# A change to a kernel

A Trainium2 kernel in Tile for eight cores. Each change is traced through the code before it is run; then its result is given, and at the end why.

## The inputs

From the reference program:

~~~python
D_MODEL = 1024
BATCH = 1
SEQ = 512
DEPTH = 2
N_MIXERS = 2
N_HEADS = 16
A_LATENT = 128
A_VHEAD = 64
IDX_HEADS = 8
IDX_DIM = 64
TOPK_MAX = 256
Q_BLOCK = 128
B_KV_HEADS = 2
B_HEAD_DIM = 64
WINDOW = 128
D_FF = ((8 * D_MODEL + 3 * 256 - 1) // (3 * 256)) * 256
REL_BUCKETS = 32
REL_MAX_DIST = 128
EPS = 1e-6
A_SIZES = [N_HEADS * A_LATENT, A_LATENT, IDX_HEADS * IDX_DIM, IDX_DIM, IDX_HEADS]
A_IN = sum(A_SIZES)
B_SIZES = [N_HEADS * B_HEAD_DIM, B_KV_HEADS * B_HEAD_DIM, B_KV_HEADS * B_HEAD_DIM]
B_IN = sum(B_SIZES)
N_A_LAYERS = (DEPTH + 1) // 2
N_B_LAYERS = DEPTH // 2
kernel_name = "hybrid_dsa_swa_sink_t5bias_swiglu"
_drawn_inputs = setup_float32
def setup_float32(seed: int = 0) -> dict:
    key = jax.random.key(0)
    ks = jax.random.split(key, 20)
    f = jnp.float32
    def w(k, shape, fan_in):
        return jax.random.normal(k, shape, f) * (fan_in ** -0.5)
    def gain(k, shape):
        return 1.0 + 0.02 * jax.random.normal(k, shape, f)
    return {
        "x": jax.random.normal(ks[0], (BATCH, SEQ, D_MODEL), f),
        "rel_bias": 0.5 * jax.random.normal(ks[1], (REL_BUCKETS, N_HEADS), f),
        "attn_norm": gain(ks[2], (DEPTH, D_MODEL)),
        "ffn_norm": gain(ks[3], (DEPTH, D_MODEL)),
        "final_norm": gain(ks[4], (D_MODEL,)),
        "a_w_in": w(ks[5], (N_A_LAYERS, D_MODEL, A_IN), D_MODEL),
        "a_latent_norm": gain(ks[6], (N_A_LAYERS, A_LATENT)),
        "a_w_uv": w(ks[7], (N_A_LAYERS, N_HEADS, A_LATENT, A_VHEAD), A_LATENT),
        "a_w_out": w(ks[8], (N_A_LAYERS, N_HEADS * A_VHEAD, D_MODEL), N_HEADS * A_VHEAD),
        "b_w_in": w(ks[9], (N_B_LAYERS, D_MODEL, B_IN), D_MODEL),
        "b_b_in": 0.02 * jax.random.normal(ks[10], (N_B_LAYERS, B_IN), f),
        "b_sinks": 0.5 * jax.random.normal(ks[11], (N_B_LAYERS, N_HEADS), f),
        "b_w_out": w(ks[12], (N_B_LAYERS, N_HEADS * B_HEAD_DIM, D_MODEL), N_HEADS * B_HEAD_DIM),
        "b_b_out": 0.02 * jax.random.normal(ks[13], (N_B_LAYERS, D_MODEL), f),
        "ffn_w_gate_up": w(ks[14], (DEPTH, D_MODEL, 2 * D_FF), D_MODEL),
        "ffn_w_down": w(ks[15], (DEPTH, D_FF, D_MODEL), D_FF),
    }
def setup_float32(seed=0):
    import zlib
    import numpy as np
    out = dict(_drawn_inputs(seed))
    spreads = {}
    factors = {'ffn_norm': 2.842,
     'final_norm': 8.289,
     'a_latent_norm': 6.796,
     'b_b_in': 21.914,
     'b_sinks': 31.51,
     'b_b_out': 18.451}
    for name, (base, spread) in spreads.items():
        noise = np.random.default_rng([zlib.crc32(name.encode()), seed]).standard_normal(out[name].shape)
        drawn = base * np.exp(spread * noise) if base else spread * noise
        out[name] = __import__('jax').numpy.asarray(drawn.astype(out[name].dtype))
    for name, factor in factors.items():
        out[name] = (out[name] * factor).astype(out[name].dtype)
    return out
def setup_inputs():
    return {k: jnp.asarray(v).astype(jnp.bfloat16) for k, v in setup_float32(0).items()}
~~~

## The kernel

This version passes the check below.

~~~python
import ml_dtypes
import numpy as np
import concourse.bass as bass
from concourse import mybir
G8 = [list(range(8))]
BF = mybir.dt.bfloat16
F32 = mybir.dt.float32
AF = mybir.ActivationFunctionType
ALU = mybir.AluOpType
AX = mybir.AxisListType
NEG = -1e30
DFF_C = 352
EPS = 1e-6
ALL = ("core_a", "core_b", "hbm")
def input_shard_spec():
    return {
        "rel_bias": (None, ALL),
        "a_w_uv": (None, ALL, None, None),
        "a_w_out": (None, ALL, None),
        "b_sinks": (None, ALL),
        "b_w_out": (None, ALL, None),
        "ffn_w_down": (None, ALL, None),
    }
def _bucket(n):
    n = np.maximum(n, 0)
    nf = np.maximum(n, 16).astype(np.float32)
    large = 16 + (np.log(nf / np.float32(16)) / np.float32(np.log(8.0)) * np.float32(16)).astype(np.int32)
    large = np.minimum(large, 31)
    return np.where(n < 16, n, large)
def _consts():
    c = {}
    p = np.arange(128)
    eye = np.eye(128, dtype=np.float32)
    c["eyes"] = np.concatenate([eye, eye[127 - (8 * (p % 16) + p // 16)].T], axis=1).astype(ml_dtypes.bfloat16)
    z = np.zeros((128, 16 + 128), np.float32)
    z[p, p % 16] = 1.0
    z[2 * ((p % 64) // 16) + p // 64, 16 + p] = 1.0
    c["sel"] = z
    for name, m, w0, blocks in (("cm1", 48, 128, {1: 0}), ("cm2", 64, 256, {2: 0, 3: 1})):
        cm = np.full((8, m, w0), NEG, np.float32)
        for core in range(8):
            for blk, x in blocks.items():
                w = 64 * (blk + 1)
                for hf in range(2):
                    for t in range(16):
                        tok = 128 * blk + 8 * t + core
                        s = hf * w + np.arange(w)
                        s = s // 128 * 128 + 8 * (s % 16) + s % 128 // 16
                        cm[core, 16 * (hf * 2 + x) + t, :w] = np.where(s <= tok, -1e-25 * s, NEG)
        c[name] = cm
    oh = np.zeros((33, 768), np.float32)
    x = np.arange(384)
    rel = 255 - x
    b = _bucket(rel)
    oh[b, x] = 1.0
    oh[31, :384] -= 1.0
    oh[32, :384] = (rel < 0)
    oh[b, 384 + x] += 1.0
    oh[32, 384:] = (rel < 0) | (rel >= 128)
    c["oh"] = oh.astype(ml_dtypes.bfloat16)
    return c
class Plan:
    LAT = 0.16
    def __init__(self, slots):
        self.eng = {}
        self.done = {}
        self.slots = {k: [0.0] * n for k, n in slots.items()}
        self.run_list = []
        self.fill = None
        self.slack = 0.02
    def add(self, gen, at=0.0, prio=None, first=None):
        self.run_list.append([gen, first, at, prio or (lambda: (0, 0))])
    def _start(self, rq):
        t = rq["at"]
        for d in rq["deps"]:
            if isinstance(d, str):
                if d not in self.done:
                    return None
                d = self.done[d]
            t = max(t, d)
        ready = t
        for tag in set(rq["alloc"]):
            n = rq["alloc"].count(tag)
            s = sorted(v for v in self.slots[tag] if v is not None)
            if len(s) < n:
                return None
            t = max(t, s[n - 1])
        for e in rq["eng"]:
            t = max(t, self.eng.get(e, 0.0))
        rq["pick"] = None
        if rq["alt"]:
            rq["pick"] = min((max(t, self.eng.get(e, 0.0)) + d + rq["bias"].get(e, 0.0), e) for e, d in rq["alt"].items())[1]
            t = max(t, self.eng.get(rq["pick"], 0.0))
        return t, ready
    def _step(self, item, token):
        try:
            item[1] = item[0].send(token)
            item[1]["at"] = item[2]
        except StopIteration:
            self.run_list.remove(item)
    def go(self):
        for it in list(self.run_list):
            if it[1] is None:
                self._step(it, None)
            else:
                it[1]["at"] = it[2]
        while self.run_list:
            cands = []
            for it in self.run_list:
                s = self._start(it[1])
                if s is not None:
                    cands.append((s[0], s[1], it))
            lim = min(c[0] for c in cands) + self.slack
            t, _, it = min((c for c in cands if c[0] <= lim), key=lambda c: (c[2][3](), c[0], c[1]))
            rq = it[1]
            end = t
            if rq["pick"]:
                rq["eng"] = {rq["pick"]: rq["alt"][rq["pick"]]}
            if "PE" in rq["eng"] and self.fill:
                self.fill(t - self.eng.get("PE", 0.0))
            for e, d in rq["eng"].items():
                self.eng[e] = t + d
                end = max(end, t + d)
            if rq["dma"]:
                end = max(t + 0.55, self.eng.get("dma", 0.0)) + rq["dma"]
                self.eng["dma"] = end
                end += 0.3
            for tag in rq["alloc"]:
                s = self.slots[tag]
                k = min((v, k) for k, v in enumerate(s) if v is not None)[1]
                s[k] = None
                rq["held"].append((tag, k))
            for h in rq["free"]:
                for tag, k in h:
                    self.slots[tag][k] = end + self.LAT
            token = end + self.LAT
            if rq["sets"]:
                self.done[rq["sets"]] = token
            self._step(it, token)
def rq(eng, deps=(), alloc=(), held=None, free=(), sets=None, dma=0.0, alt=None, bias=None):
    return dict(eng=eng, deps=deps, alloc=list(alloc), held=[] if held is None else held, free=free, sets=sets, dma=dma, alt=alt, bias=bias or {})
def mm(n, cols=128):
    return n * max(0.035, 0.062 * cols / 128)
def act(cols):
    return (cols + 130) / 1200.0
def dve(cols):
    return (cols + 65) / 960.0
def kernel(tc, ins, outs):
    nc = tc.nc
    ins = {k: v[:] for k, v in ins.items()}
    pid = nc.partition_id()
    C = _consts()
    d_eyes = nc.inline_tensor(C["eyes"], name="c_eyes")
    d_sel = nc.inline_tensor(C["sel"], name="c_sel")
    d_cm1 = nc.inline_tensor(C["cm1"], name="c_cm1")
    d_cm2 = nc.inline_tensor(C["cm2"], name="c_cm2")
    d_oh = nc.inline_tensor(C["oh"], name="c_oh")
    line = nc.dram_tensor("bias_line", [2, 768], BF)
    with tc.sbuf_pool(name="w", bufs=1) as wp, tc.sbuf_pool(name="s", bufs=1) as sp, \
            tc.psum_pool(name="pbig", bufs=1) as pbig, tc.psum_pool(name="pfl", bufs=1) as pfl, tc.manual_schedule():
        def big(slot, shape, dt=F32):
            if isinstance(slot, tuple):
                slot = slot[1]
            return pbig.tile(shape, dt, name=f"big{slot}", tag=f"b{slot}")
        zf = sp.tile([128, 512], BF, name="zf")
        nc.vector.memset(zf[:], 0.0)
        flt = pfl.tile([128, 512], F32, name="flt")
        def keep_warm(n):
            for _ in range(n):
                nc.tensor.matmul(flt[:], lhsT=zf[:, 0:128], rhs=zf[:], start=True, stop=True)
        fpool = tc.sbuf_pool(name="f", bufs=1)
        fp = fpool.__enter__()
        nc.scalar.preload_act_table_set("natural_log_exp_and_others")
        kvh = pid // 4
        xrow = fp.tile([64, 1024], BF, name="xrow")
        xv = ins["x"][0].rearrange("(j r) d -> r j d", r=8)
        eyes = sp.tile([128, 256], BF, name="eyes")
        vec = fp.tile([16, 128], BF, name="vec")
        win = ins["a_w_in"][0].rearrange("(k p) f -> p k f", p=128)
        w_ki = fp.tile([128, 8, 72], BF, name="w_ki")
        w_qi = [fp.tile([128, 2, 640], BF, name=f"w_qi{c}") for c in range(4)]
        rbx = fp.tile([33, 2], BF, name="rbx")
        oh = fp.tile([33, 768], BF, name="oh")
        self_ = sp.tile([128, 144], F32, name="self")
        latg = fp.tile([64, 128], BF, name="latg")
        cm1 = sp.tile([48, 128], F32, name="cm1")
        cm2 = sp.tile([64, 256], F32, name="cm2")
        w_q = wp.tile([128, 8, 256], BF, name="w_q")
        def load_qi(e, c):
            e.dma_start(out=w_qi[c][:], in_=win[:, 2 * c:2 * c + 2, 2048:2688])
        nc.gpsimd.dma_start(out=vec[:], in_=ins["attn_norm"].rearrange("l (k p) -> (l k) p", p=128))
        nc.gpsimd.dma_start(out=rbx[0:32, :], in_=ins["rel_bias"])
        nc.gpsimd.dma_start(out=oh[:], in_=d_oh[:])
        nc.scalar.dma_start(out=eyes[:], in_=d_eyes[:])
        nc.scalar.dma_start(out=w_ki[:], in_=win[:, :, 2688:2760])
        nc.sync.dma_start(out=xrow[:], in_=xv[bass.ds(pid, 1)].rearrange("o j d -> (o j) d"))
        load_qi(nc.sync, 0)
        load_qi(nc.sync, 1)
        load_qi(nc.sync, 2)
        load_qi(nc.sync, 3)
        nc.gpsimd.dma_start(out=self_[:], in_=d_sel[:])
        nc.gpsimd.dma_start(out=latg[:], in_=ins["a_latent_norm"].to_broadcast([64, 128]))
        ident = eyes[:, 0:128]
        anti = eyes[:, 128:256]
        nc.vector.memset(rbx[32:33, :], NEG)
        ones = sp.tile([128, 128], BF, name="ones")
        nc.vector.memset(ones[:], 1.0)
        epsc = sp.tile([128, 1], F32, name="epsc")
        nc.vector.memset(epsc[:], EPS)
        vec2 = sp.tile([35, 128], BF, name="vec2")
        w_uv = wp.tile([128, 2, 64], BF, name="w_uv")
        w_ao = wp.tile([128, 1024], BF, name="w_ao")
        w_bq = wp.tile([128, 8, 128], BF, name="w_bq")
        w_bkv = wp.tile([128, 8, 128], BF, name="w_bkv")
        sinkb = sp.tile([128, 2], BF, name="sinkb")
        w_bo = wp.tile([128, 1024], BF, name="w_bo")
        w_gu = [wp.tile([128, 8, 2, 384], BF, name=f"w_gu{l}") for l in range(2)]
        w_dn = [wp.tile([128, 3, 1024], BF, name=f"w_dn{l}") for l in range(2)]
        bwin = ins["b_w_in"][0].rearrange("(k p) f -> p k f", p=128)
        kx = sp.tile([128, 8, 64], F32, name="kx")
        kvx = sp.tile([128, 4, 128], BF, name="kvx")
        kvtx = sp.tile([128, 8, 64], BF, name="kvtx")
        hx = sp.tile([128, 8, 8, 64], BF, name="hx")
        mx1 = sp.tile([128, 3, 128], BF, name="mx1")
        mx2 = sp.tile([128, 4, 256], BF, name="mx2")
        rsx = [[sp.tile([128, 8, 8, 16], BF, name=f"rsx{s}_{b}") for b in range(4)] for s in range(4)]
        agx = [[sp.tile([128, 8, 8, 16], BF, name=f"agx{s}_{b}") for b in range(4)] for s in range(3)]
        ox = sp.tile([128, 4, 1024], BF, name="ox")
        outsx = [kx[:], kvx[:], kvtx[:], hx[:], mx1[:], mx2[:], ox[:]] + [t[:] for r in rsx for t in r] + [t[:] for r in agx for t in r]
        NS = 6 + 16 + 12 + 4
        with tc.collective(replica_groups=G8, shared_outs=outsx, sems=NS) as cc:
            slot = [0]
            def send(dst, src, acq=None, **kw):
                s = cc.sems[slot[0]]
                slot[0] += 1
                inc = cc.remote_dma_broadcast_einops(dst, src, remote_sem=s, **kw)
                cc.wait_inc(s, inc, acquire=[dst if acq is None else acq])
            qbd = fp.tile([128, 3, 2, 4, 16], F32, name="qbd")
            nc.vector.memset(qbd[:], 0.0)
            selw = fp.tile([128, 3, 208], F32, name="selw")
            nc.vector.memset(selw[:], 0.0)
            nc.gpsimd.memset(vec2[:], 0.0)
            for l in range(2):
                nc.gpsimd.memset(w_gu[l][:, :, :, 352:384], 0.0)
            keep_warm(7)
            gps = big(2, [128, 16], BF)
            nc.tensor.transpose(gps[:], vec[:], ident[0:16, 0:16])
            gA = sp.tile([128, 16], F32, name="gA")
            nc.vector.tensor_copy(gA[:], gps[:])
            xps = [big(i, [128, 4, 64], BF) for i in range(2)]
            for k in range(8):
                nc.tensor.transpose(xps[k // 4][:, k % 4, :], xrow[:, 128 * k:128 * k + 128], ident[0:64, 0:64])
            keep_warm(1)
            xg0 = fp.tile([128, 8, 64], F32, name="xg0")
            sq0 = fp.tile([128, 8, 64], BF, name="sq0")
            hh = fp.tile([128, 8, 64], BF, name="hh")
            hl = fp.tile([128, 8, 64], BF, name="hl")
            x0 = fp.tile([128, 8, 64], F32, name="x0")
            hv = [slice(0, 4), slice(4, 8)]
            for i in range(2):
                nc.scalar.activation(sq0[:, hv[i]], xps[i][:], AF.Square)
                nc.vector.tensor_tensor(out=xg0[:, hv[i]], in0=xps[i][:], in1=gA[:, hv[i]].unsqueeze(2).to_broadcast([128, 4, 64]), op=ALU.mult)
            rs0 = fp.tile([128, 64], F32, name="rs0")
            for i in range(2):
                nc.scalar.copy(hh[:, hv[i]], xg0[:, hv[i]])
                nc.vector.tensor_tensor(out=hl[:, hv[i]], in0=xg0[:, hv[i]], in1=hh[:, hv[i]], op=ALU.subtract)
            sm0 = big(2, [128, 512])
            ss0 = sm0[:, 0:64]
            for k in range(8):
                nc.tensor.matmul(ss0, lhsT=ones[:], rhs=sq0[:, k, :], start=(k == 0), stop=(k == 7))
            def rstd(out, ss, d):
                nc.scalar.activation(out, ss, AF.Ln, scale=1.0 / d, bias=epsc[0:ss.shape[0], 0:1])
                nc.scalar.activation(out, out, AF.Exp, scale=-0.5)
            rstd(rs0[:], ss0, 1024)
            kps = big(3, [72, 64])
            keep_warm(1)
            for i, h in enumerate((hh, hl)):
                for k in range(8):
                    nc.tensor.matmul(kps[:], lhsT=w_ki[:, k, :], rhs=h[:, k, :], start=(k == 0 and i == 0), stop=(k == 7 and i == 1))
            ki = fp.tile([128, 64], F32, name="ki")
            wT = fp.tile([8, 48], F32, name="wT")
            nc.vector.tensor_tensor(out=ki[0:64, :], in0=kps[0:64, :], in1=rs0[0:64, :], op=ALU.mult)
            gki = nc.vector.tensor_tensor(out=ki[64:128, :], in0=kps[0:64, :], in1=rs0[0:64, :], op=ALU.mult)
            send(kx[:], ki[:], repeat="R p f -> S p R f")
            h0 = fp.tile([128, 8, 64], BF, name="h0")
            gh0 = nc.vector.tensor_tensor(out=h0[:], in0=xg0[:], in1=rs0[:].unsqueeze(1).to_broadcast([128, 8, 64]), op=ALU.mult)
            send(hx[:], h0[:], repeat="R p k t -> S p R k t")
            nc.scalar.copy(wT[:], kps[64:72, 16:64])
            for i in range(2):
                nc.scalar.copy(x0[:, hv[i]], xps[i][:])
            nc.sync.dma_start(out=cm1[:], in_=d_cm1[bass.ds(pid, 1)].rearrange("o p f -> (o p) f"))
            def after(dma, g):
                tc.add_manual_dep(dma.ins, g.ins.name, mybir.DependencyInfo(mybir.DependencyClass.Sync, mybir.DependencyReason.DATA), reason="order the loads")
            after(nc.sync.dma_start(out=w_q[:], in_=win[:, :, bass.ds(pid * 256, 256)]), gh0)
            nc.sync.dma_start(out=cm2[:], in_=d_cm2[bass.ds(pid, 1)].rearrange("o p f -> (o p) f"))
            qps = [big(4, [128, 48])[:], big(2, [128, 48])[:], big(5, [128, 48])[:], big(6, [128, 48])[:]]
            for c in (0, 1, 2, 3):
                for i, h in enumerate((hh, hl)):
                    for k in range(2):
                        st, en = (c == 0 and k == 0 and i == 0), (c == 3 and k == 1 and i == 1)
                        for f in range(4):
                            nc.tensor.matmul(qps[f], lhsT=w_qi[c][:, k, 128 + 128 * f:256 + 128 * f], rhs=h[:, 2 * c + k, 16:64], start=st, stop=en)
                if c == 2:
                    wps2 = big(3, [128, 3, 16])
                    nc.tensor.matmul(wps2[:].rearrange("p g t -> p (g t)"), lhsT=self_[0:8, 16:144], rhs=wT[:], start=True, stop=True)
                    wtmp = fp.tile([128, 3, 16], F32, name="wtmp")
                    nc.vector.tensor_tensor(out=wtmp[:], in0=wps2[:], in1=self_[:, 0:16].unsqueeze(1).to_broadcast([128, 3, 16]), op=ALU.mult)
                    nc.gpsimd.tensor_copy(selw[:, :, 96:112], wtmp[:])
                if c < 2:
                    keep_warm(1)
            for f in range(4):
                for par in range(2):
                    pp = slice(64 * par, 64 * par + 64)
                    e = nc.vector.tensor_copy if f < 2 else nc.scalar.copy
                    e(qbd[pp, :, par, f, :], qps[f][pp, :].rearrange("p (g t) -> p g t", g=3))
            cps = big(4, [64, 128])
            for k in range(8):
                nc.tensor.matmul(cps[:], lhsT=h0[:, k, :], rhs=w_qi[k // 2][:, k % 2, 0:128], start=(k == 0), stop=(k == 7))
            lsb = fp.tile([2, 768], BF, name="lsb")
            lps = [big(v, [2, 384]) for v in range(2)]
            for v in range(2):
                nc.tensor.matmul(lps[v][:], lhsT=rbx[:], rhs=oh[:, 384 * v:384 * v + 384], start=True, stop=True)
            nc.scalar.copy(lsb[:, 0:384], lps[0][:])
            nc.scalar.copy(lsb[:, 384:768], lps[1][:])
            nc.sync.dma_start(out=line[:], in_=lsb[:])
            hk = sp.tile([128, 2, 2, 256], BF, name="hk")
            hank = [hk[:, 0], hk[:, 1]]
            for v in range(2):
                base = line[0:1, 384 * v:384 * v + 256]
                nc.sync.dma_start(out=hk[:, v], in_=bass.AP(base.tensor, base.offset, [[1, 128], [768, 2], [1, 256]]))
            sc1 = sp.tile([48, 128], F32, name="sc1")
            sc2 = sp.tile([64, 256], F32, name="sc2")
            rw = [fp.tile([128, 128 * (g + 2)], F32, name=f"rw{g}") for g in range(3)]
            fin = [None, None]
            def dots(bk, g, c0, n, eng):
                dps = big(bk, [128, 512])
                nb = n // 128
                nc.tensor.matmul(dps[:, 0:n].rearrange("p (b r t) -> p b r t", r=8, t=16), lhsT=qbd[:, g].rearrange("p a j t -> p (a j t)"),
                                 rhs=kx[:].rearrange("p r (b t) -> p b r t", b=4)[:, c0 // 128:c0 // 128 + nb], start=True, stop=True)
                if eng:
                    nc.scalar.activation(rw[g][:, c0:c0 + n], dps[:, 0:n], AF.Relu)
                else:
                    nc.vector.tensor_scalar(out=rw[g][:, c0:c0 + n], in0=dps[:, 0:n], scalar1=0.0, scalar2=None, op0=ALU.max)
            def headsum(sps, m, gs, xs):
                last = (gs[-1], 1)
                for g in gs:
                    n = 64 * (g + 2)
                    for hf_ in range(2):
                        x = xs[g] + hf_ * 2
                        nc.tensor.matmul(sps[:, 0:n], lhsT=selw[:, g, 96 - 16 * x:96 - 16 * x + m], rhs=rw[g][:, hf_ * n:hf_ * n + n], start=(g == gs[0] and hf_ == 0), stop=((g, hf_) == last))
            def topk(key, sc, m, w, rows, dst, nx):
                half = m - rows
                cost = (w + 66) / 960.0
                wk = [sp.tile([m, w], F32, name=f"wk{key}{i}") for i in range(2)]
                srt = sp.tile([m, 128], F32, name=f"srt{key}")
                cur = sc
                t = 0.0
                for it in range(16):
                    t = yield rq({"DVE": cost}, [t])
                    nc.vector.max(out=srt[:, 8 * it:8 * it + 8], in_=cur[:])
                    if it < 15:
                        t = yield rq({"DVE": cost}, [t])
                        nxt = wk[it % 2]
                        nc.vector.match_replace(out=nxt[:], in_to_replace=srt[:, 8 * it:8 * it + 8], in_values=cur[:], imm_value=-3e38)
                        cur = nxt
                t = yield rq({"DVE": 0.14}, [t])
                srt2 = sp.tile([rows, 128], F32, name=f"srt2{key}")
                nc.vector.tensor_copy(srt2[:], srt[half:m, :])
                t = yield rq({"DVE": 0.2}, [t])
                mrg = sp.tile([rows, 128], F32, name=f"mrg{key}")
                nc.vector.tensor_tensor(out=mrg[:], in0=srt[0:rows, :], in1=srt2[:, ::-1], op=ALU.max)
                t = yield rq({"DVE": 0.2}, [t])
                nc.vector.tensor_reduce(out=thr[key][0:rows, :], in_=mrg[:], axis=AX.X, op=ALU.min)
                t = yield rq({"DVE": 0.07}, [t])
                nc.vector.tensor_copy(thr[key][half:m, :], thr[key][0:rows, :])
                t = yield rq({"DVE": (w / 2 + 66) / 960.0}, [t])
                msk = sp.tile([m, w], BF, name=f"msk{key}")
                nc.vector.tensor_scalar(out=msk[:], in0=sc[:], scalar1=thr[key][:, 0:1], scalar2=NEG, op0=ALU.is_lt, op1=ALU.mult)
                t = yield rq({"Pool": 0.1}, [t], dma=0.2 * nx, sets=f"mask{key}")
                send(dst[:], msk[:], repeat="R (x t) f -> S (R t) x f", sizes={"x": nx, "t": 16})
            thr = {1: sp.tile([48, 1], F32, name="thr1"), 2: sp.tile([64, 1], F32, name="thr2")}
            nc.gpsimd.memset(thr[1][:], 0.0)
            tk1 = topk(1, sc1, 48, 128, 16, mx1, 3)
            tk2 = topk(2, sc2, 64, 256, 32, mx2, 4)
            tk1_rq = tk1.send(None)
            dots(5, 0, 0, 128, 1)
            dots(6, 0, 128, 128, 0)
            dots(1, 2, 0, 256, 1)
            csq = fp.tile([64, 128], F32, name="csq")
            css = fp.tile([64, 1], F32, name="css")
            nc.scalar.activation(csq[:], cps[:], AF.Square, accum_out=css[:])
            crs = fp.tile([64, 1], F32, name="crs")
            rstd(crs[:], css[:], 128)
            sps1 = big(0, [48, 128])
            headsum(sps1, 48, (0,), {0: 0})
            nc.vector.tensor_tensor(out=sc1[:], in0=sps1[:], in1=cm1[:], op=ALU.add)
            tk1_rq = tk1.send(0.0)
            kv = fp.tile([64, 128], BF, name="kv")
            nc.vector.scalar_tensor_tensor(out=kv[:], in0=cps[:], scalar=crs[:, 0:1], in1=latg[:], op0=ALU.mult, op1=ALU.mult)
            dots(5, 2, 256, 256, 1)
            kvps = big(3, [128, 64], BF)
            nc.tensor.transpose(kvps[:], kv[:], ident[0:64, 0:64])
            kvt = fp.tile([128, 64], BF, name="kvt")
            gkv = nc.scalar.copy(kvt[:], kvps[:])
            send(kvtx[:], kvt[:], repeat="R p f -> S p R f")
            send(kvx[:], kv[:], repeat="R (b t) f -> S (R t) b f", sizes={"b": 4, "t": 16})
            dots(6, 1, 0, 384, 1)
            for _ in range(8):
                tk1_rq = tk1.send(0.0)
            sps2 = big(2, [64, 256])
            headsum(sps2, 64, (2, 1), {1: 0, 2: 1})
            xT = []
            for b in range(4):
                t = sp.tile([128, 8, 16], F32, name=f"xT{b}")
                nc.gpsimd.tensor_copy(t[:], x0[:, :, 16 * b:16 * b + 16])
                xT.append(t)
            kvT = sp.tile([128, 512], BF, name="kvT")
            nc.gpsimd.tensor_copy(kvT[:].rearrange("p (b r t) -> p b r t", r=8, t=16), kvtx[:].rearrange("p r (b t) -> p b r t", b=4))
            fpool.__exit__(None, None, None)
            rpool = tc.sbuf_pool(name="r", bufs=4, reuse_waits="tile")
            rp = rpool.__enter__()
            rpool3 = tc.sbuf_pool(name="r3", bufs=3, reuse_waits="tile")
            rp3 = rpool3.__enter__()
            qB, kB, vB = {}, {}, {}
            for b in range(4):
                qB[b] = sp.tile([128, 2, 128], BF, name=f"qB{b}")
                nc.gpsimd.memset(qB[b][:], 0.0)
            nc.vector.tensor_tensor(out=sc2[:], in0=sps2[:], in1=cm2[:], op=ALU.add)
            P = Plan({"big": 7})
            credit = [0.0]
            def fill(gap):
                credit[0] += max(gap, 0.0) * 0.58 / 0.263
                n = int(min(credit[0], gap / 0.28))
                credit[0] -= n
                keep_warm(n)
            P.fill = fill
            inflight = [gkv]
            def gated(out, in_, after=None):
                dma = nc.sync.dma_start(out=out, in_=in_)
                g = inflight[-2] if len(inflight) > 1 else inflight[0]
                if after is None:
                    g = gkv
                else:
                    inflight.append(dma)
                tc.add_manual_dep(dma.ins, g.ins.name, mybir.DependencyInfo(mybir.DependencyClass.Sync, mybir.DependencyReason.DATA), reason="pace the weight loads")
            def loads():
                def ffn_parts(l):
                    gv = ins["ffn_w_gate_up"][l].rearrange("(k p) f -> p k f", p=128)
                    for j in range(2):
                        for k in range(0, 8, 4):
                            yield w_gu[l][:, k:k + 4, j, 0:352], gv[:, k:k + 4, bass.ds(pid * 352 + j * 2816, 352)]
                    yield w_dn[l][:, 0:1], ins["ffn_w_down"][l, 0:128].rearrange("(j p) d -> p j d", p=128)
                    yield w_dn[l][:, 1:2], ins["ffn_w_down"][l, 128:256].rearrange("(j p) d -> p j d", p=128)
                    yield w_dn[l][0:96, 2], ins["ffn_w_down"][l, 256:352]
                yield rq({"SP": 0.1})
                smalls = [(vec2[0:16, :], ins["ffn_norm"].rearrange("l (k p) -> (l k) p", p=128)),
                          (vec2[16:24, :], ins["final_norm"].rearrange("(k p) -> k p", p=128)),
                          (vec2[24:32, :], ins["b_b_out"][0].rearrange("(k p) -> k p", p=128)),
                          (vec2[32:33, :], ins["b_b_in"][:, bass.ds(pid * 128, 128)]),
                          (vec2[33:34, 0:64], ins["b_b_in"][:, bass.ds(kvh * 64 + 1024, 64)]),
                          (vec2[34:35, 64:128], ins["b_b_in"][:, bass.ds(kvh * 64 + 1152, 64)]),
                          (sinkb[:], ins["b_sinks"].to_broadcast([128, 2])),
                          (w_uv[:], ins["a_w_uv"][0].rearrange("h r d -> r h d")), (w_ao[:], ins["a_w_out"][0])]
                parts = list(ffn_parts(0))
                for o, i in parts[0:2]:
                    gated(o, i, 1)
                for o, i in smalls:
                    gated(o, i)
                parts = parts[2:]
                parts += [(w_bq[:], bwin[:, :, bass.ds(pid * 128, 128)]), (w_bkv[:, :, 0:64], bwin[:, :, bass.ds(kvh * 64 + 1024, 64)]),
                          (w_bkv[:, :, 64:128], bwin[:, :, bass.ds(kvh * 64 + 1152, 64)]), (w_bo[:], ins["b_w_out"][0])]
                parts += list(ffn_parts(1))
                t = 4.0
                for n, (o, i) in enumerate(parts):
                    t = yield rq({"SP": 1.5}, [t])
                    gated(o, i, 1)
            gB = sp.tile([128, 35], F32, name="gB")
            bqs = sp.tile([128, 1], F32, name="bqs")
            def small_gains():
                h = []
                t = yield rq({"PE": 0.1}, [3.0], alloc=["big"], held=h)
                ps = big(h[0], [128, 36], BF)
                nc.tensor.transpose(ps[:, 0:35], vec2[:], ident[0:35, 0:35])
                t = yield rq({"DVE": 0.25}, [t], free=[h], sets="gB")
                nc.vector.tensor_copy(gB[:], ps[:, 0:35])
                nc.vector.tensor_scalar(out=bqs[:], in0=gB[:, 32:33], scalar1=0.125, scalar2=None, op0=ALU.mult)
            def gain(i):
                return gA[:, 8 * i:8 * i + 8] if i < 2 else gB[:, 8 * i - 16:8 * i - 8]
            def either(n, deps, **kw):
                return rq({}, deps, alt={"ACT": act(n), "DVE": dve(n)}, **kw)
            def copy(r, out, in_):
                (nc.scalar.copy if r["pick"] == "ACT" else nc.vector.tensor_copy)(out, in_)
            def scatter(stage, b, yps, t, dn):
                a = rp.tile([128, 8, 8, 16], BF, name="a2a", tag="a2a")
                tt = [0, 0]
                for hf in range(2):
                    r = either(512, [t[hf]], free=[dn[hf:hf + 1]])
                    tt[hf] = yield r
                    copy(r, a[:, 4 * hf:4 * hf + 4], yps[hf][:])
                t = yield rq({"Pool": 0.1}, tt, dma=0.73)
                send(rsx[stage][b][:], a[:], rearrange="R p S d t -> S p R d t")
                return t
            def residual(stage, b, t, gidx, bias):
                if bias:
                    yield rq({"Pool": 0.3}, ["gB"])
                    nc.gpsimd.tensor_tensor(out=xT[b][:], in0=xT[b][:], in1=gain(5).unsqueeze(2).to_broadcast([128, 8, 16]), op=ALU.add)
                h = []
                r = rq({}, [t], alloc=["big"], held=h, alt={"PE": mm(8), "DVE": 1.25}, bias={"DVE": 0.5})
                t = yield r
                ps = big(h[0], [128, 256])
                part = rsx[stage][b]
                if r["pick"] == "PE":
                    acc = ps[:, 0:128].rearrange("p (k t) -> p k t", k=8)
                    for c in range(8):
                        nc.tensor.matmul(acc, lhsT=ident, rhs=part[:, c], start=(c == 0), stop=(c == 7))
                else:
                    acc_t = rp.tile([128, 8, 16], F32, name="acc", tag="acc")
                    acc = acc_t[:]
                    nc.vector.tensor_reduce(out=acc, in_=part[:].rearrange("p r k t -> p k t r"), axis=AX.X, op=ALU.add)
                t = yield rq({"DVE": 0.2}, [t])
                x = sp.tile([128, 8, 16], F32, name=f"x{stage}_{b}")
                nc.vector.tensor_tensor(out=x[:], in0=acc, in1=xT[b][:], op=ALU.add)
                xT[b] = x
                t1 = yield rq({"ACT": 0.2}, [t])
                sq = rp.tile([128, 8, 16], BF, name="sq", tag="sq")
                nc.scalar.activation(sq[:], x[:], AF.Square)
                t2 = yield rq({"Pool": 0.35}, [t, "gB"])
                xg = rp.tile([128, 8, 16], F32, name="xg", tag="xg")
                nc.gpsimd.tensor_tensor(out=xg[:], in0=x[:], in1=gain(gidx).unsqueeze(2).to_broadcast([128, 8, 16]), op=ALU.mult)
                t = yield rq({"PE": mm(1)}, [t1])
                nc.tensor.matmul(ps[:, 128:256], lhsT=ones[:], rhs=sq[:].rearrange("p k t -> p (k t)"), start=True, stop=True)
                t = yield rq({"DVE": 0.2}, [t], free=[h])
                ss = rp.tile([128, 16], F32, name="ss", tag="ss")
                nc.vector.tensor_reduce(out=ss[:], in_=ps[:, 128:256].rearrange("p (k t) -> p t k", k=8), axis=AX.X, op=ALU.add)
                t = yield rq({"ACT": 0.4}, [t])
                rs = rp.tile([128, 16], F32, name="rs", tag="rs")
                rstd(rs[:], ss[:], 1024)
                r = rq({}, [t, t2], alt={"DVE": 0.2, "Pool": 0.36})
                t = yield r
                hb = rp.tile([128, 8, 16], BF, name="hb", tag="hb")
                (nc.vector if r["pick"] == "DVE" else nc.gpsimd).tensor_tensor(out=hb[:], in0=xg[:], in1=rs[:].unsqueeze(1).to_broadcast([128, 8, 16]), op=ALU.mult)
                return hb, t
            def gather(stage, b, hb, t):
                t = yield rq({"Pool": 0.1}, [t], dma=0.73)
                send(agx[stage][b][:], hb[:], repeat="R p k t -> S p R k t")
                return t
            def softmax(lg, cols, t, cs):
                nm = rp.tile([128, 2], F32, name="nm", tag="nm")
                sm = rp.tile([128, 2], F32, name="sm_", tag="sm_")
                rc = rp.tile([128, 2], F32, name="rc", tag="rc")
                pr = [rp3.tile([128, 520], BF, name=f"pr{h}", tag=f"pr{h}") for h in range(2)]
                dg = [rp3.tile([128, 128], BF, name=f"dg{h}", tag=f"dg{h}") for h in range(2)]
                pt = [rp3.tile([128, 4, 128], BF, name=f"pt{h}", tag=f"pt{h}") for h in range(2)]
                n = cols.stop - cols.start
                tm, te, td, tt, tv = [0, 0], [0, 0], [0, 0], [0, 0], [0, 0]
                for h in range(2):
                    tm[h] = yield rq({"DVE": dve(n)}, [t[h]])
                    nc.vector.tensor_reduce(out=nm[:, h:h + 1], in_=lg[h][:, cols], axis=AX.X, op=ALU.max, negate=True)
                for h in range(2):
                    te[h] = yield rq({"ACT": act(n) + 0.1}, [tm[h]])
                    nc.scalar.activation(pr[h][:, cols], lg[h][:, cols], AF.Exp, bias=nm[:, h:h + 1], accum_out=sm[:, h:h + 1])
                for h in range(2):
                    td[h] = yield rq({"DVE": 0.08}, [te[h]])
                    nc.vector.reciprocal(rc[:, h:h + 1], sm[:, h:h + 1])
                    r = rq({}, [td[h]], alt={"DVE": 0.17, "ACT": 0.2})
                    td[h] = yield r
                    if r["pick"] == "ACT":
                        nc.scalar.activation(dg[h][:], ident, AF.Copy, scale=rc[:, h:h + 1])
                    else:
                        nc.vector.tensor_scalar(out=dg[h][:], in0=ident, scalar1=rc[:, h:h + 1], scalar2=None, op0=ALU.mult)
                    tt[h] = yield rq({"PE": mm(len(cs))}, [td[h]])
                    for i, c in enumerate(cs):
                        nc.tensor.matmul(lg[h][:, 128 * i:128 * i + 128], lhsT=pr[h][:, c:c + 128], rhs=dg[h][:], start=True, stop=True)
                m = len(cs)
                for h in range(2):
                    src = lg[h][:, 0:128 * m].rearrange("p (c t) -> p c t", c=m)
                    r = either(128 * m, [tt[h]])
                    tv[h] = yield r
                    copy(r, pt[h][:, 0:m], src)
                return pt, tv
            def spread(ap):
                return ap.rearrange("p (x t r) -> p x r t", r=8, t=16)
            def attn_a(b):
                nk = b + 1
                n = 128 * nk
                hq = []
                t = yield rq({"PE": mm(16)}, [2.2 * b], alloc=["big"], held=hq)
                qp = big(hq[0], [128, 2, 128])
                for h in range(2):
                    for k in range(8):
                        nc.tensor.matmul(qp[:, h, :].rearrange("p (r t) -> p r t", r=8), lhsT=w_q[:, k, 128 * h:128 * h + 128],
                                         rhs=hx[:, :, k, 16 * b:16 * b + 16], start=(k == 0), stop=(k == 7))
                t = yield rq({"ACT": act(256)}, [t], free=[hq])
                qT = sp.tile([128, 2, 128], BF, name=f"qT{b}")
                nc.scalar.mul(qT[:], qp[:], 128.0 ** -0.5)
                hl_ = []
                tl = [0, 0]
                lg = []
                lo = max(0, n - 256)
                tl[0] = yield rq({"PE": mm(2, n) + mm(1, 256)}, [t, "hank"] + ([f"mask{min(b, 2)}"] if b else []), alloc=["big", "big"], held=hl_)
                for h in range(2):
                    if h:
                        tl[1] = yield rq({"PE": mm(2, n) + mm(1, 256)}, [])
                    lg.append(big(hl_[h], [128, 512]))
                    nc.tensor.matmul(lg[h][:, 0:n], lhsT=qT[:, h, :], rhs=kvT[:, 0:n], start=True, stop=False)
                    nc.tensor.matmul(lg[h][:, lo:n].rearrange("p (x r t) -> p x r t", r=8, t=16), lhsT=anti, rhs=spread(hank[0][:, h, 256 - (n - lo):256]), start=False, stop=b == 0)
                    if b > 0:
                        m = mx1[:, 0:3:2, :] if b == 1 else mx2[:, b - 2:b + 1:2, 0:64 * nk]
                        nc.tensor.matmul(lg[h][:, 0:n].rearrange("p (x s) -> p x s", x=2), lhsT=ident, rhs=m, start=False, stop=True)
                pt, tv = yield from softmax(lg, slice(0, n), tl, [128 * j for j in range(nk)])
                oT = [rp3.tile([128, 128], BF, name=f"oT{h}", tag=f"oT{h}") for h in range(2)]
                to = [0, 0]
                for h in range(2):
                    t = yield rq({"PE": mm(nk)}, [tv[h]])
                    for j in range(nk):
                        nc.tensor.matmul(lg[h][:, 0:128], lhsT=kvx[:, j, :], rhs=pt[h][:, j], start=(j == 0), stop=(j == nk - 1))
                    r = either(128, [t])
                    to[h] = yield r
                    copy(r, oT[h][:], lg[h][:, 0:128])
                t = yield rq({"PE": mm(2)}, to)
                for h in range(2):
                    nc.tensor.matmul(lg[0][64 * h:64 * h + 64, 256:384], lhsT=w_uv[:, h, :], rhs=oT[h][:], start=True, stop=True)
                r = either(128, [t], free=[hl_])
                t = yield r
                ov = rp3.tile([128, 128], BF, name="ov", tag="ov")
                copy(r, ov[:], lg[0][:, 256:384])
                dn = []
                t = yield rq({"PE": mm(16, 64)}, [t], alloc=["big", "big"], held=dn)
                yps = [big(dn[hf], [128, 4, 8, 16]) for hf in range(2)]
                for hf in range(2):
                    for d in range(8):
                        nc.tensor.matmul(yps[hf][:, :, d, :], lhsT=w_ao[:, 128 * d:128 * d + 128], rhs=ov[:, 64 * hf:64 * hf + 64].rearrange("p (s t) -> p s t", s=4), start=True, stop=True)
                return (yield from scatter(0, b, yps, [t, t], dn))
            def ffn(l, b, t):
                ag = agx[2 * l][b]
                hg = []
                ps = []
                tj = [0, 0]
                for f in range(3):
                    tj[0] = yield rq({"PE": mm(8)}, [t], alloc=["big", "big"] if f == 0 else [], held=hg)
                    if f == 0:
                        ps = [big(hg[i], [128, 3, 128]) for i in range(2)]
                    for k in range(8):
                        nc.tensor.matmul(ps[0][:, f, :].rearrange("p (r t) -> p r t", r=8), lhsT=w_gu[l][:, k, 0, 128 * f:128 * f + 128],
                                         rhs=ag[:, :, k, :], start=(k == 0), stop=(k == 7))
                th = rp3.tile([128, 3, 128], F32, name="th", tag="th")
                t1 = yield rq({"ACT": act(384)}, [tj[0]])
                nc.scalar.activation(th[:], ps[0][:], AF.Exp, scale=-1.0)
                for f in range(3):
                    tj[1] = yield rq({"PE": mm(8)}, [])
                    for k in range(8):
                        nc.tensor.matmul(ps[1][:, f, :].rearrange("p (r t) -> p r t", r=8), lhsT=w_gu[l][:, k, 1, 128 * f:128 * f + 128],
                                         rhs=ag[:, :, k, :], start=(k == 0), stop=(k == 7))
                    if f == 0:
                        t1 = yield rq({"DVE": 0.28}, [t1])
                        nc.vector.tensor_scalar(out=th[:], in0=th[:], scalar1=1e18, scalar2=None, op0=ALU.min)
                    elif f == 1:
                        t1 = yield rq({"ACT": 2 * act(384)}, [t1])
                        nc.scalar.activation(th[:], th[:], AF.Ln, bias=1.0)
                        nc.scalar.activation(th[:], th[:], AF.Exp, scale=-1.0)
                    else:
                        t1 = yield rq({"DVE": dve(384)}, [t1])
                        nc.vector.tensor_tensor(out=th[:], in0=ps[0][:], in1=th[:], op=ALU.mult)
                t = yield rq({"DVE": dve(384)}, [t1, tj[1]], free=[hg])
                ac = rp3.tile([128, 3, 128], BF, name="ac", tag="ac")
                nc.vector.tensor_tensor(out=ac[:], in0=th[:], in1=ps[1][:], op=ALU.mult)
                dn = []
                ty = [0, 0]
                for hf in range(2):
                    ty[hf] = yield rq({"PE": mm(24, 68)}, [t], alloc=[] if hf else ["big", "big"], held=dn)
                    if hf == 0:
                        yps = [big(dn[i], [128, 4, 8, 16]) for i in range(2)]
                    for d in range(8):
                        for f in range(3):
                            q = 128 if f < 2 else 96
                            nc.tensor.matmul(yps[hf][:, :, d, :], lhsT=w_dn[l][0:q, f, 128 * d:128 * d + 128], rhs=ac[0:q, f, 64 * hf:64 * hf + 64].rearrange("p (s t) -> p s t", s=4), start=(f == 0), stop=(f == 2))
                return (yield from scatter(1 + 2 * l, b, yps, ty, dn))
            def attn_b(b, t):
                ag = agx[1][b]
                hq = []
                tq = yield rq({"PE": mm(8)}, [t, "gB"], alloc=["big", "big"], held=hq)
                qp = big(hq[0], [128, 128])
                kp = big(hq[1], [128, 3, 128])
                def proj(w, out):
                    for k in range(8):
                        nc.tensor.matmul(out.rearrange("p (r t) -> p r t", r=8), lhsT=w[:, k, :], rhs=ag[:, :, k, :], start=(k == 0), stop=(k == 7))
                proj(w_bq, qp[:])
                tk_ = yield rq({"PE": mm(8)}, [])
                proj(w_bkv, kp[:, 0, :])
                t1 = yield rq({"ACT": 0.4}, [tq])
                for h in range(2):
                    hp = slice(64 * h, 64 * h + 64)
                    nc.scalar.activation(qB[b][hp, h, :], qp[hp, :], AF.Identity, bias=bqs[hp, 0:1], scale=0.125)
                kB[b] = sp.tile([128, 128], BF, name=f"kB{b}")
                t3 = yield rq({"DVE": 0.2}, [tk_])
                vt = rp.tile([128, 128], BF, name="vt", tag="vt")
                nc.vector.tensor_scalar(out=vt[64:128, :], in0=kp[64:128, 0, :], scalar1=gB[64:128, 34:35], scalar2=None, op0=ALU.add)
                t2 = yield rq({"DVE": 0.4}, [tk_])
                for h in range(2):
                    nc.vector.tensor_scalar(out=kB[b][64 * h:64 * h + 64, :], in0=kp[0:64, 0, :], scalar1=gB[0:64, 33:34], scalar2=None, op0=ALU.add)
                t3 = yield rq({"PE": 0.06}, [t2])
                nc.tensor.matmul(kp[:, 2, 0:64], lhsT=vt[64:128, :], rhs=ident[64:128, 64:128], start=True, stop=True)
                t3 = yield rq({"DVE": 0.15}, [t3], free=[hq], sets=f"kv{b}")
                vB[b] = sp.tile([128, 64], BF, name=f"vB{b}")
                nc.vector.tensor_copy(vB[b][:], kp[:, 2, 0:64])
                kbs = [b] if b == 0 else [b - 1, b]
                o0 = 256 - 128 * len(kbs)
                hl_ = []
                lg = []
                tl = [0, 0]
                for h in range(2):
                    tl[h] = yield rq({"PE": mm(2 * len(kbs)) + 0.03}, [t1, t2] + ([f"kv{b - 1}"] if b else []), alloc=[] if h else ["big", "big"], held=hl_)
                    lg.append(big(hl_[h], [128, 512]))
                    for kb in kbs:
                        c0 = 128 * (kb - b + 1)
                        nc.tensor.matmul(lg[h][:, c0:c0 + 128], lhsT=qB[b][:, h, :], rhs=kB[kb][:], start=True, stop=False)
                        nc.tensor.matmul(lg[h][:, c0:c0 + 128].rearrange("p (x r t) -> p x r t", r=8, t=16), lhsT=anti, rhs=spread(hank[1][:, h, c0:c0 + 128]), start=False, stop=True)
                    nc.tensor.matmul(lg[h][:, 256:257], lhsT=ident, rhs=sinkb[:, h:h + 1], start=True, stop=True)
                pt, tv = yield from softmax(lg, slice(o0, 257), tl, [128 * (kb - b + 1) for kb in kbs])
                t = yield rq({"PE": mm(2 * len(kbs))}, tv + [t3])
                for h in range(2):
                    for i, kb in enumerate(kbs):
                        nc.tensor.matmul(lg[0][64 * h:64 * h + 64, 384:512], lhsT=vB[kb][:], rhs=pt[h][:, i], start=(i == 0), stop=(i == len(kbs) - 1))
                r = either(128, [t], free=[hl_])
                t = yield r
                ov = rp3.tile([128, 128], BF, name="ov", tag="ov")
                copy(r, ov[:], lg[0][:, 384:512])
                dn = []
                t = yield rq({"PE": mm(16, 64)}, [t], alloc=["big", "big"], held=dn)
                yps = [big(dn[hf], [128, 4, 8, 16]) for hf in range(2)]
                for hf in range(2):
                    for d in range(8):
                        nc.tensor.matmul(yps[hf][:, :, d, :], lhsT=w_bo[:, 128 * d:128 * d + 128], rhs=ov[:, 64 * hf:64 * hf + 64].rearrange("p (s t) -> p s t", s=4), start=True, stop=True)
                return (yield from scatter(2, b, yps, [t, t], dn))
            def final(b, h, t):
                hf = []
                t = yield rq({"PE": mm(8)}, [t], alloc=["big", "big"], held=hf)
                fps = [big(hf[i], [16, 4, 128], BF) for i in range(2)]
                for k in range(8):
                    nc.tensor.transpose(fps[k // 4][:, k % 4, :], h[:, k, :], ident)
                orow = rp.tile([128, 8, 8, 16], BF, name="orow", tag="a2a")[0:16].rearrange("p s d t -> p (s d t)")
                t1 = yield rq({"ACT": act(512)}, [t])
                nc.scalar.copy(orow[:, 0:512], fps[0][:].rearrange("p k d -> p (k d)"))
                t2 = yield rq({"DVE": dve(512)}, [t], free=[hf])
                nc.vector.tensor_copy(orow[:, 512:1024], fps[1][:].rearrange("p k d -> p (k d)"))
                t = yield rq({"Pool": 0.1}, [t1, t2], dma=0.73)
                send(ox[:, b, :], orow, repeat="R t f -> S (t R) f")
                yield rq({"SP": 0.1}, [t])
                nc.sync.dma_start(out=outs[0][0, 128 * b:128 * b + 128, :], in_=ox[:, b, :])
            stage = [0] * 4
            def chain(b):
                t = yield from attn_a(b)
                stage[b] = 1
                hb, t = yield from residual(0, b, t, 2, False)
                t = yield from gather(0, b, hb, t)
                stage[b] = 2
                t = yield from ffn(0, b, t)
                stage[b] = 3
                hb, t = yield from residual(1, b, t, 1, False)
                t = yield from gather(1, b, hb, t)
                stage[b] = 4
                t = yield from attn_b(b, t)
                stage[b] = 5
                hb, t = yield from residual(2, b, t, 3, True)
                t = yield from gather(2, b, hb, t)
                stage[b] = 6
                t = yield from ffn(1, b, t)
                stage[b] = 7
                hb, t = yield from residual(3, b, t, 4, False)
                yield from final(b, hb, t)
            def rank(b):
                return lambda: (stage[b], b)
            P.done["hx"] = 0.0
            P.done["hank"] = 0.0
            P.add(loads())
            P.add(tk1, prio=lambda: (-2, 0), first=tk1_rq)
            P.add(tk2, 4, prio=lambda: (-29, 0))
            P.add(small_gains())
            for b in range(4):
                P.add(chain(b), prio=rank(b))
            P.go()
            rpool3.__exit__(None, None, None)
            rpool.__exit__(None, None, None)
~~~

## The check

Each version is built for the chip and then run in the instruction-level simulator with its race detector on. The run must end, and the outputs must be finite and agree with the reference within bounds. A version can fail by a data race, a semaphore race, a deadlock, NaN or inf, wrong values, a read of memory that it has not written, or a refusal by the build. The simulator fills memory that was never written with NaN and refuses most reads of bytes that still belong to an earlier tile. Tile gives a tile its slot at its first write; tiles of one tag take their slots in the order in which the code first writes them, while other ready work may be reordered; a deadlock over slots is found when the kernel is built.

## Change 1, to the kernel above

~~~diff
--- before.py
+++ after.py
@@ -316,18 +316,6 @@
             cps = big(4, [64, 128])
             for k in range(8):
                 nc.tensor.matmul(cps[:], lhsT=h0[:, k, :], rhs=w_qi[k // 2][:, k % 2, 0:128], start=(k == 0), stop=(k == 7))
-            lsb = fp.tile([2, 768], BF, name="lsb")
-            lps = [big(v, [2, 384]) for v in range(2)]
-            for v in range(2):
-                nc.tensor.matmul(lps[v][:], lhsT=rbx[:], rhs=oh[:, 384 * v:384 * v + 384], start=True, stop=True)
-            nc.scalar.copy(lsb[:, 0:384], lps[0][:])
-            nc.scalar.copy(lsb[:, 384:768], lps[1][:])
-            nc.sync.dma_start(out=line[:], in_=lsb[:])
-            hk = sp.tile([128, 2, 2, 256], BF, name="hk")
-            hank = [hk[:, 0], hk[:, 1]]
-            for v in range(2):
-                base = line[0:1, 384 * v:384 * v + 256]
-                nc.sync.dma_start(out=hk[:, v], in_=bass.AP(base.tensor, base.offset, [[1, 128], [768, 2], [1, 256]]))
             sc1 = sp.tile([48, 128], F32, name="sc1")
             sc2 = sp.tile([64, 256], F32, name="sc2")
             rw = [fp.tile([128, 128 * (g + 2)], F32, name=f"rw{g}") for g in range(3)]
@@ -386,6 +374,18 @@
             dots(5, 0, 0, 128, 1)
             dots(6, 0, 128, 128, 0)
             dots(1, 2, 0, 256, 1)
+            lsb = fp.tile([2, 768], BF, name="lsb")
+            lps = [big(2 + 2 * v, [2, 384]) for v in range(2)]
+            for v in range(2):
+                nc.tensor.matmul(lps[v][:], lhsT=rbx[:], rhs=oh[:, 384 * v:384 * v + 384], start=True, stop=True)
+            nc.scalar.copy(lsb[:, 0:384], lps[0][:])
+            nc.scalar.copy(lsb[:, 384:768], lps[1][:])
+            nc.sync.dma_start(out=line[:], in_=lsb[:])
+            hk = sp.tile([128, 2, 2, 256], BF, name="hk")
+            hank = [hk[:, 0], hk[:, 1]]
+            for v in range(2):
+                base = line[0:1, 384 * v:384 * v + 256]
+                nc.sync.dma_start(out=hk[:, v], in_=bass.AP(base.tensor, base.offset, [[1, 128], [768, 2], [1, 256]]))
             csq = fp.tile([64, 128], F32, name="csq")
             css = fp.tile([64, 1], F32, name="css")
             nc.scalar.activation(csq[:], cps[:], AF.Square, accum_out=css[:])
@@ -405,7 +405,7 @@
             send(kvtx[:], kvt[:], repeat="R p f -> S p R f")
             send(kvx[:], kv[:], repeat="R (b t) f -> S (R t) b f", sizes={"b": 4, "t": 16})
             dots(6, 1, 0, 384, 1)
-            for _ in range(8):
+            for _ in range(12):
                 tk1_rq = tk1.send(0.0)
             sps2 = big(2, [64, 256])
             headsum(sps2, 64, (2, 1), {1: 0, 2: 1})
~~~

### Trace

1. The hunks in diff order.
 - Hunk 1 removes the `lsb`/`lps`/`line`/`hk` block from after the `cps` matmuls. There `lps` used tags b0 and b1.
 - Hunk 2 reinserts it after `dots(1, 2, 0, 256, 1)` with `big(2 + 2 * v, [2, 384])`: v=0 gives tag b2, v=1 gives tag b4. The other lines are unchanged.
 - Hunk 3 changes the loop of `tk1.send(0.0)` from 8 to 12 trips, on `sc1`, `wk1*`, `srt1`.

2. Removal. Which waits went with the block? `hank` is read only in `attn_a` and `attn_b`, inside `P.go()`. `sc1`, `rw` and `dots` use none of the moved names. Tag b0 now runs `xps[0]`, then `sps1`; tag b1 runs `xps[1]`, then `dots(1, ...)`. The last readers of `xps` are `nc.scalar.copy(x0[:, hv[i]], xps[i][:])`, earlier in the code and dependent on nothing moved. Both tags close.

3. Operands of the new place. `rbx` and `oh` were loaded at the head and `rbx[32:33, :]` was memset, all before. A [2, 384] fp32 output is 1536 bytes per partition, inside one 2 KiB bank. The `lsb`, `line` and `hk` shapes are unchanged, and `lsb` is still created before `fpool.__exit__`. `line` is written and then read through two DMAs; the Trainium skill says a DMA reading another's bytes needs its completion semaphore, and Tile tracks that dependence on the named tensor. There is no growth in space.

4. Tag b2, for `lps[0]`. The order is `gps`, `sm0`, `qps[1]`, `lps[0]`, `sps2`. The last readers of `qps[1]` are the `qbd` copies with f=1 on VectorE, before `dots`. `lps[0]` is read by `nc.scalar.copy(lsb[:, 0:384], lps[0][:])`, and `sps2` is first written much later by `headsum(sps2, ...)`. b2 closes.

5. Tag b4, for `lps[1]`. The order is `qps[0]`, `cps`, `lps[1]`, with `bufs=1`. Is `cps` finished when `lps[1]` is first written? Its readers are `nc.scalar.activation(csq[:], cps[:], AF.Square, accum_out=css[:])` and `nc.vector.scalar_tensor_tensor(out=kv[:], in0=cps[:], ...)`. Both stand after the moved block. The release of `cps` depends on all its accessors, so the first write of `lps[1]` waits for both.

6. Can those readers run first? The kernel is under `tc.manual_schedule()`, and `Plan` exists to choose the emitted order, so each engine is taken in code order. ScalarE's order is copy of `lps[0]`, copy of `lps[1]`, then `csq`. The copy of `lps[1]` waits for the TensorE matmul, the matmul waits for the release of `cps`, and that waits for `csq` behind the copy. In that code order `csq` cannot pass the waiting copy. The ring is closed.

7. A second ring crosses TensorE. After the `lps[1]` matmul come `headsum(sps1, ...)` and the `kv` transpose; the skill says matmuls start in program order. On VectorE, `sc1 = sps1 + cm1` waits for that headsum, then one `tk1` max, then `kv`. So `kv`, the last reader of `cps`, sits behind work that sits behind the `lps[1]` matmul. Even `csq` issued early would leave this ring.

8. Could free reordering dissolve it? `csq`, `rstd` and `kv` need only `cps`, `epsc` and `latg`, so a scheduler free to hoist them would release b4. Nothing printed under `manual_schedule` hoists them; the body of that mode is not printed, which leaves a small doubt. Could it instead be an overwrite of `cps`? The slot is given only on release, so stale reads do not come before the wait.

9. Loop of 12. `topk` yields once before each of 16 maxes and 15 replaces, 31 yields. The first send of None stops before max 0; the send after `sc1` does max 0; 12 more do replace 0, max 1, up to max 6, and stop before replace 6. The remaining request goes to `P.add(tk1, ..., first=tk1_rq)`. No step is lost or repeated, `thr` is not reached, and `sc1` is complete. The change delays the `sc2` add on VectorE. It closes.

10. Weighing: the one fault is b4. `lps[1]` needs the slot of `cps` while `cps` has two later readers that stand behind consumers of `lps[1]` and of the matmuls after it. It holds in code order on every run, and a slot cycle of this kind is found at build. The forecast is a deadlock.

Verdict before the run: it deadlocks (chance of passing: 6 in 100).

### Result

The version deadlocked.

~~~text
concourse.bass_interp.DeadlockException: Deadlock detected!
Tile big4_405 (needed by I-407, InstMatmult from kernel.py::380) is waiting for a slot of tag 'b4' of pool 'pbig' (bufs=1); all of that tag's slots are held by big4_374.
If the tiles on a line above must be live at the same time, raise bufs= for their tag or give some of them another tag.
Core 0, ins I-409, InstTensorCopy from kernel.py::382 deadlocked waiting for instruction I-407, InstMatmult from kernel.py::380 to complete in instruction I-409
Core 0, ins I-410, InstDMACopy from kernel.py::383 deadlocked waiting for instruction I-409, InstTensorCopy from kernel.py::382 to complete in instruction I-410
Core 0, ins I-412, InstDMACopy from kernel.py::388 deadlocked waiting for instruction I-410, InstDMACopy from kernel.py::383 to complete in instruction I-412
Core 0, ins I-413, InstDMACopy from kernel.py::388 deadlocked waiting for instruction I-410, InstDMACopy from kernel.py::383 to complete in instruction I-413
Core 0, ins I-413, InstDMACopy from kernel.py::388 deadlocked waiting for instruction I-412, InstDMACopy from kernel.py::388 to start in instruction I-413
Core 0, ins I-416, InstActivation from kernel.py::391 deadlocked waiting for instruction I-409, InstTensorCopy from kernel.py::382 to start in instruction I-416
Core 0, ins I-418, InstActivation from kernel.py::272 deadlocked waiting for instruction I-416, InstActivation from kernel.py::391 to complete in instruction I-418
Core 0, ins I-419, InstActivation from kernel.py::273 deadlocked waiting for instruction I-418, InstActivation from kernel.py::272 to complete in instruction I-419
Core 0, ins I-421, InstMatmult from kernel.py::338 deadlocked waiting for instruction I-407, InstMatmult from kernel.py::380 to start in instruction I-421
Core 0, ins I-422, InstMatmult from kernel.py::338 deadlocked waiting for instruction I-421, InstMatmult from /op
~~~

## Trying a fix

Steps 5 and 6 found it: big4_405, written by I-407, is `lps[1]`, and big4_374, the holder of `b4`, is `cps`; I-409 copies `lps[1]` and I-416 is `csq`. `lps[1]` needs a tag with readers already emitted; `b3` qualifies, `wps2` being read.

~~~diff
--- before.py
+++ after.py
@@ -376,5 +376,5 @@
             dots(1, 2, 0, 256, 1)
             lsb = fp.tile([2, 768], BF, name="lsb")
-            lps = [big(2 + 2 * v, [2, 384]) for v in range(2)]
+            lps = [big(2 + v, [2, 384]) for v in range(2)]
             for v in range(2):
                 nc.tensor.matmul(lps[v][:], lhsT=rbx[:], rhs=oh[:, 384 * v:384 * v + 384], start=True, stop=True)
~~~

Tag `b3` now runs `kps`, `wps2`, `lps[1]`, `kvps`. The reader `wtmp` precedes the moved block, and the copy of `lps[1]` precedes the transpose into `kvps` without needing it, so both rings open while `cps` keeps `b4`. Bank size and pool totals stay the same. The remaining risk is the loop of 12, whose different starting point shifts the plan's order; every step of `tk1` is still emitted once, so that weighs little. Chance of passing: 93 in 100.

The patched version passed the check.

The run confirms that `b3` serves `lps[1]` and that the loop of 12 passes beside it; the patched version was not run on a chip. The patch cures the fault. It gives up nothing of the change: `kvps` gains a wait for the copy of `lps[1]`, but its input `kv` already comes after that copy, through `csq` on ScalarE. Tag `b0` would be another place, since the readers of `xps[0]` stand earlier too.

## Why change 1 failed

A slot is released only after all accessors of its tile. Under a kept code order an accessor cannot pass an earlier instruction of its own engine, so it never runs if that instruction waits, directly or through other instructions, for the write that needs the slot. The ring follows from the single slot per tag, `bufs=1` in `pbig`, and from the kept code order. Before the change the block took b0 and b1, whose `xps` tiles had had their last readers, the `x0` copies, above it.

On a chip. The build stops while the instructions are being ordered, so no program exists and nothing reaches a chip.

The trace in hindsight. Step 5 decided it, with step 6 closing the ring; both hold. Step 6's reading of `tc.manual_schedule()` and step 8's doubt rested on a body that is not printed. The message settles them: I-416 waits for I-409 "to start", and I-421 for I-407 likewise, so code order was kept. The I-421 line agrees with the TensorE part of step 7's second ring; the printed lines do not reach `kv`.

Step 9's count holds: 13 resumptions with 0.0, one after `sc1` and twelve in the loop, perform max 0 to 6 and replace 0 to 5. The loop of 12 stays in the patched version, which passed.

To carry over. When a block with PSUM tiles is moved under a kept code order and given new single-slot tags, list the current holder of each new tag and check its every reader. A reader above the block's first write to that tag is not held by that write. One below it is safe only if nothing it waits for, by data or by its engine's order, waits for that write.
